# Per-head output scaling of the mLSTM moved into the iterations of the sparse attention on the Vector engine, with the counts and conditions around it

A Trainium2 kernel in raw Bass, reviewed for correctness before it was run.

## The reference

~~~python
import jax, jax.numpy as jnp
from jax import lax
import numpy as np
import math
D_MODEL = 1024
BATCH = 1
SEQ = 512
DEPTH = 2
N_A_LAYERS = DEPTH // 2
N_B_LAYERS = DEPTH - N_A_LAYERS
CHUNK = 128
GMLP_WIDTH = 2 * D_MODEL
GMLP_GROUPS = 16
GMLP_GROUP_DIM = GMLP_WIDTH // GMLP_GROUPS
N_HEADS = 16
HEAD_DIM = D_MODEL // N_HEADS
Q_BLOCK = 128
FFN_HIDDEN = -(-8 * D_MODEL // (3 * 256)) * 256
EPS = 1e-6
def rms_norm(x, g):
    xf = x.astype(jnp.float32)
    y = xf * lax.rsqrt(jnp.mean(xf * xf, axis=-1, keepdims=True) + EPS)
    return (y * g.astype(jnp.float32)).astype(x.dtype)
def layer_norm(x, g, b):
    xf = x.astype(jnp.float32)
    mu = jnp.mean(xf, axis=-1, keepdims=True)
    xc = xf - mu
    y = xc * lax.rsqrt(jnp.mean(xc * xc, axis=-1, keepdims=True) + EPS)
    return (y * g.astype(jnp.float32) + b.astype(jnp.float32)).astype(x.dtype)
def modulate(h, shift, scale):
    return h * (1 + scale[:, None, :]) + shift[:, None, :]
def swiglu(h, w_gu, w_down):
    gu = h @ w_gu
    g, u = jnp.split(gu, 2, axis=-1)
    return (jax.nn.silu(g) * u) @ w_down
def gmlp_mixer(h, w_in, b_in, ln_g, ln_b, w_s, b_s, w_out):
    B, S, _ = h.shape
    z = jax.nn.gelu(h @ w_in + b_in)
    u, v = jnp.split(z, 2, axis=-1)
    v = layer_norm(v, ln_g, ln_b)
    v = v.reshape(B, S // CHUNK, CHUNK, GMLP_GROUPS, GMLP_GROUP_DIM)
    causal = jnp.tril(jnp.ones((CHUNK, CHUNK), dtype=w_s.dtype))
    ws = w_s * causal[None]
    v = jnp.einsum('gts,bnsgc->bntgc', ws, v) + b_s.T[:, :, None]
    y = u * v.reshape(B, S, GMLP_WIDTH)
    return y @ w_out
def shared_kv(x, mod_kv, kv_norm_g, kv_w, kv_b_f, k_norm_g):
    B, S, _ = x.shape
    shift, scale = jnp.split(mod_kv, 2, axis=-1)
    h = modulate(rms_norm(x, kv_norm_g), shift, scale)
    kvf = h @ kv_w
    k = kvf[..., :D_MODEL].reshape(B, S, N_HEADS, HEAD_DIM)
    k = rms_norm(k, k_norm_g).transpose(0, 2, 1, 3)
    v = kvf[..., D_MODEL:2 * D_MODEL].reshape(B, S, N_HEADS, HEAD_DIM).transpose(0, 2, 1, 3)
    f_logit = kvf[..., 2 * D_MODEL:].astype(jnp.float32) + kv_b_f.astype(jnp.float32)
    dcum = jnp.cumsum(jax.nn.log_sigmoid(f_logit), axis=1).transpose(0, 2, 1)
    return k, v, dcum
def fox_attention(q, k, v, dcum):
    B, H, S, Dh = q.shape
    nb = S // Q_BLOCK
    qb = q.reshape(B, H, nb, Q_BLOCK, Dh).transpose(2, 0, 1, 3, 4)
    db = dcum.reshape(B, H, nb, Q_BLOCK).transpose(2, 0, 1, 3)
    kpos = jnp.arange(S)
    scale = HEAD_DIM ** -0.5
    def block(args):
        qi, di, i = args
        qpos = i * Q_BLOCK + jnp.arange(Q_BLOCK)
        logits = jnp.einsum('bhqd,bhkd->bhqk', qi, k).astype(jnp.float32) * scale
        logits = logits + di[..., :, None] - dcum[..., None, :]
        logits = jnp.where(kpos[None, :] <= qpos[:, None], logits, -jnp.inf)
        p = jax.nn.softmax(logits, axis=-1)
        return jnp.einsum('bhqk,bhkd->bhqd', p.astype(v.dtype), v)
    o = lax.map(block, (qb, db, jnp.arange(nb)))
    return o.transpose(1, 2, 0, 3, 4).reshape(B, H, S, Dh)
def fox_mixer(h, w_qg, q_norm_g, w_o, k, v, dcum):
    B, S, _ = h.shape
    qg = h @ w_qg
    q = qg[..., :D_MODEL].reshape(B, S, N_HEADS, HEAD_DIM)
    q = rms_norm(q, q_norm_g).transpose(0, 2, 1, 3)
    gate = jax.nn.sigmoid(qg[..., D_MODEL:])
    o = fox_attention(q, k, v, dcum).transpose(0, 2, 1, 3).reshape(B, S, D_MODEL)
    return (o * gate) @ w_o
def first_inputs(seed: int = 0) -> dict:
    key = jax.random.key(seed)
    ks = jax.random.split(key, 26)
    D, F, GW = D_MODEL, FFN_HIDDEN, GMLP_WIDTH
    def nrm(k, shape, scale):
        return jax.random.normal(k, shape, jnp.float32) * scale
    def gain(k, shape):
        return 1.0 + nrm(k, shape, 0.05)
    return {
        "x": nrm(ks[0], (BATCH, SEQ, D), 1.0),
        "c": nrm(ks[1], (BATCH, D), 1.0),
        "ada_w": nrm(ks[2], (DEPTH, D, 6 * D), 0.5 * D ** -0.5),
        "ada_b": nrm(ks[3], (DEPTH, 6 * D), 0.01),
        "pre_mix_g": gain(ks[4], (DEPTH, D)),
        "post_mix_g": gain(ks[5], (DEPTH, D)),
        "pre_ffn_g": gain(ks[6], (DEPTH, D)),
        "post_ffn_g": gain(ks[7], (DEPTH, D)),
        "ffn_w_gu": nrm(ks[8], (DEPTH, D, 2 * F), D ** -0.5),
        "ffn_w_down": nrm(ks[9], (DEPTH, F, D), F ** -0.5),
        "a_w_in": nrm(ks[10], (N_A_LAYERS, D, 2 * GW), D ** -0.5),
        "a_b_in": nrm(ks[11], (N_A_LAYERS, 2 * GW), 0.01),
        "a_ln_g": gain(ks[12], (N_A_LAYERS, GW)),
        "a_ln_b": nrm(ks[13], (N_A_LAYERS, GW), 0.01),
        "a_w_s": nrm(ks[14], (N_A_LAYERS, GMLP_GROUPS, CHUNK, CHUNK), 0.5 * CHUNK ** -0.5),
        "a_b_s": 1.0 + nrm(ks[15], (N_A_LAYERS, GMLP_GROUPS, CHUNK), 0.1),
        "a_w_out": nrm(ks[16], (N_A_LAYERS, GW, D), GW ** -0.5),
        "kv_ada_w": nrm(ks[17], (D, 2 * D), 0.5 * D ** -0.5),
        "kv_ada_b": nrm(ks[18], (2 * D,), 0.01),
        "kv_norm_g": gain(ks[19], (D,)),
        "kv_w": nrm(ks[20], (D, 2 * D + N_HEADS), D ** -0.5),
        "kv_b_f": jax.random.uniform(ks[21], (N_HEADS,), jnp.float32, 1.0, 5.0),
        "k_norm_g": gain(ks[22], (HEAD_DIM,)),
        "b_w_qg": nrm(ks[23], (N_B_LAYERS, D, 2 * D), D ** -0.5),
        "b_q_norm_g": gain(ks[24], (N_B_LAYERS, HEAD_DIM)),
        "b_w_o": nrm(ks[25], (N_B_LAYERS, D, D), D ** -0.5),
    }
def first_block(x, c, ada_w, ada_b, pre_mix_g, post_mix_g, pre_ffn_g, post_ffn_g,
              ffn_w_gu, ffn_w_down, a_w_in, a_b_in, a_ln_g, a_ln_b, a_w_s, a_b_s,
              a_w_out, kv_ada_w, kv_ada_b, kv_norm_g, kv_w, kv_b_f, k_norm_g,
              b_w_qg, b_q_norm_g, b_w_o):
    c_act = jax.nn.silu(c)
    k = v = dcum = None
    for layer in range(DEPTH):
        mod = c_act @ ada_w[layer] + ada_b[layer]
        sh_m, sc_m, g_m, sh_f, sc_f, g_f = jnp.split(mod, 6, axis=-1)
        h = modulate(rms_norm(x, pre_mix_g[layer]), sh_m, sc_m)
        if layer < N_A_LAYERS:
            i = layer
            y = gmlp_mixer(h, a_w_in[i], a_b_in[i], a_ln_g[i], a_ln_b[i],
                           a_w_s[i], a_b_s[i], a_w_out[i])
        else:
            j = layer - N_A_LAYERS
            y = fox_mixer(h, b_w_qg[j], b_q_norm_g[j], b_w_o[j], k, v, dcum)
        x = x + g_m[:, None, :] * rms_norm(y, post_mix_g[layer])
        h = modulate(rms_norm(x, pre_ffn_g[layer]), sh_f, sc_f)
        y = swiglu(h, ffn_w_gu[layer], ffn_w_down[layer])
        x = x + g_f[:, None, :] * rms_norm(y, post_ffn_g[layer])
        if layer == N_A_LAYERS - 1:
            k, v, dcum = shared_kv(x, c_act @ kv_ada_w + kv_ada_b, kv_norm_g,
                                   kv_w, kv_b_f, k_norm_g)
    return x
DEPTH_2 = 1
D_PLE = 256
M_HEADS = 4
M_QK = 128
M_V = 256
M_WIDTH = M_HEADS * M_V
M_CHUNK = 64
CONV_W = 4
A_HEADS = 8
A_DH = 64
A_WIDTH = A_HEADS * A_DH
IDX_HEADS = 8
IDX_DH = 64
TOPK_MAX = 256
REL_BUCKETS = 32
REL_MAX_DIST = 128
D_MIX = M_WIDTH + A_WIDTH
PROJ_SIZES = [
    M_HEADS * M_QK,
    M_HEADS * M_QK,
    M_WIDTH,
    M_WIDTH,
    M_WIDTH,
    2 * M_HEADS,
    A_WIDTH,
    A_WIDTH,
    A_WIDTH,
    A_WIDTH,
    IDX_HEADS * IDX_DH,
    IDX_DH,
    IDX_HEADS,
]
PROJ_TOTAL = int(sum(PROJ_SIZES))
SPLIT_POINTS = [int(v) for v in np.cumsum(PROJ_SIZES)[:-1]]
def rmsnorm(x, g):
    xf = x.astype(jnp.float32)
    y = xf * lax.rsqrt(jnp.mean(xf * xf, axis=-1, keepdims=True) + EPS)
    return (y * g.astype(jnp.float32)).astype(x.dtype)
def causal_dwconv(x, w):
    S = x.shape[1]
    xp = jnp.pad(x, ((0, 0), (CONV_W - 1, 0), (0, 0)))
    y = xp[:, 0:S] * w[0]
    for j in range(1, CONV_W):
        y = y + xp[:, j:j + S] * w[j]
    return y
def mlstm_chunkwise(q, k, v, log_i, log_f):
    f32 = jnp.float32
    B, S, H, Dk = q.shape
    Dv = v.shape[-1]
    L = M_CHUNK
    NC = S // L
    def to_chunks(a):
        return a.reshape((B, NC, L) + a.shape[2:]).swapaxes(0, 1)
    qc = to_chunks(q.astype(f32))
    kc = to_chunks(k.astype(f32) * (Dk ** -0.5))
    vc = to_chunks(v.astype(f32))
    ic = to_chunks(log_i.astype(f32))
    fc = to_chunks(log_f.astype(f32))
    causal = jnp.tril(jnp.ones((L, L), dtype=bool))
    def step(carry, inp):
        C, n, m = carry
        q_, k_, v_, li, lf = inp
        b = jnp.cumsum(lf, axis=1).transpose(0, 2, 1)
        li_h = li.transpose(0, 2, 1)
        D = b[:, :, :, None] - b[:, :, None, :] + li_h[:, :, None, :]
        D = jnp.where(causal, D, -jnp.inf)
        inter = b + m[:, :, None]
        m_t = jnp.maximum(inter, D.max(-1))
        s = jnp.einsum('blhd,bshd->bhls', q_, k_) * jnp.exp(D - m_t[..., None])
        w_inter = jnp.exp(inter - m_t)
        num = (jnp.einsum('bhls,bshv->blhv', s, v_)
               + w_inter.transpose(0, 2, 1)[..., None] * jnp.einsum('blhd,bhdv->blhv', q_, C))
        den = s.sum(-1) + w_inter * jnp.einsum('blhd,bhd->bhl', q_, n)
        den = jnp.maximum(jnp.abs(den), jnp.exp(-m_t))
        h = num / den.transpose(0, 2, 1)[..., None]
        b_L = b[:, :, -1]
        g = b_L[:, :, None] - b + li_h
        m_new = jnp.maximum(b_L + m, g.max(-1))
        wk = jnp.exp(g - m_new[..., None])
        decay = jnp.exp(b_L + m - m_new)
        C_new = decay[..., None, None] * C + jnp.einsum('bhs,bshd,bshv->bhdv', wk, k_, v_)
        n_new = decay[..., None] * n + jnp.einsum('bhs,bshd->bhd', wk, k_)
        return (C_new, n_new, m_new), h
    init = (jnp.zeros((B, H, Dk, Dv), f32), jnp.zeros((B, H, Dk), f32), jnp.zeros((B, H), f32))
    _, hs = lax.scan(step, init, (qc, kc, vc, ic, fc))
    return hs.swapaxes(0, 1).reshape(B, S, H, Dv)
def t5_bucket(dist):
    max_exact = REL_BUCKETS // 2
    large = max_exact + (jnp.log(jnp.maximum(dist, 1).astype(jnp.float32) / max_exact)
                         / math.log(REL_MAX_DIST / max_exact) * (REL_BUCKETS - max_exact)).astype(jnp.int32)
    large = jnp.minimum(large, REL_BUCKETS - 1)
    return jnp.where(dist < max_exact, dist, large)
def dsa_attention(q, k, v, iq, ik, iw, rel_bias):
    B, S, H, dh = q.shape
    topk = min(TOPK_MAX, S // 4)
    NB = S // Q_BLOCK
    key_pos = jnp.arange(S)
    iq = iq * (IDX_DH ** -0.5)
    iw = iw * (IDX_HEADS ** -0.5)
    def blockify(a):
        return a.reshape((B, NB, Q_BLOCK) + a.shape[2:]).swapaxes(0, 1)
    def one_block(args):
        qb, iqb, iwb, bi = args
        t = bi * Q_BLOCK + jnp.arange(Q_BLOCK)
        sc = jax.nn.relu(jnp.einsum('bthd,bsd->bths', iqb, ik))
        score = jnp.einsum('bths,bth->bts', sc, iwb).astype(jnp.float32)
        causal = key_pos[None, :] <= t[:, None]
        score = jnp.where(causal[None], score, -jnp.inf)
        _, idx = lax.top_k(score, topk)
        k_sel = jax.vmap(lambda kb, ib: kb[ib])(k, idx)
        v_sel = jax.vmap(lambda vb, ib: vb[ib])(v, idx)
        valid = idx <= t[None, :, None]
        bucket = t5_bucket(jnp.maximum(t[None, :, None] - idx, 0))
        bias = rel_bias[bucket].astype(jnp.float32).transpose(0, 1, 3, 2)
        logits = jnp.einsum('bthd,btkhd->bthk', qb, k_sel).astype(jnp.float32) * (dh ** -0.5) + bias
        logits = jnp.where(valid[:, :, None, :], logits, -jnp.inf)
        probs = jax.nn.softmax(logits, axis=-1).astype(v.dtype)
        return jnp.einsum('bthk,btkhd->bthd', probs, v_sel)
    out = lax.map(one_block, (blockify(q), blockify(iq), blockify(iw), jnp.arange(NB)))
    return out.swapaxes(0, 1).reshape(B, S, H, dh)
def second_inputs(seed: int = 0) -> dict:
    key = jax.random.key(seed)
    ks = jax.random.split(key, 16)
    f32 = jnp.float32
    x = jax.random.normal(ks[0], (BATCH, SEQ, D_MODEL), f32)
    p = jax.random.normal(ks[1], (DEPTH_2, BATCH, SEQ, D_PLE), f32)
    w_in = jax.random.normal(ks[2], (DEPTH_2, D_MODEL, PROJ_TOTAL), f32) * D_MODEL ** -0.5
    i_bias = 0.1 * jax.random.normal(ks[3], (DEPTH_2, M_HEADS), f32)
    f_bias = jnp.linspace(3.0, 6.0, M_HEADS, dtype=f32)[None] + 0.1 * jax.random.normal(ks[4], (DEPTH_2, M_HEADS), f32)
    b_gate = jnp.concatenate([i_bias, f_bias], axis=-1)
    conv_w = jax.random.normal(ks[5], (DEPTH_2, CONV_W, 2 * M_HEADS * M_QK), f32) * CONV_W ** -0.5
    w_out = jax.random.normal(ks[6], (DEPTH_2, D_MIX, D_MODEL), f32) * D_MIX ** -0.5
    norm_in = 1.0 + 0.1 * jax.random.normal(ks[7], (DEPTH_2, D_MODEL), f32)
    m_norm = 1.0 + 0.1 * jax.random.normal(ks[8], (DEPTH_2, M_WIDTH), f32)
    rel_bias = 0.5 * jax.random.normal(ks[9], (REL_BUCKETS, A_HEADS), f32)
    w_ple = jax.random.normal(ks[10], (DEPTH_2, D_PLE, D_MODEL), f32) * D_PLE ** -0.5
    w_ple_gate = jax.random.normal(ks[11], (DEPTH_2, D_MODEL, D_MODEL), f32) * D_MODEL ** -0.5
    norm_final = 1.0 + 0.1 * jax.random.normal(ks[12], (D_MODEL,), f32)
    return {"x": x, "p": p, "w_in": w_in, "b_gate": b_gate, "conv_w": conv_w, "w_out": w_out,
            "norm_in": norm_in, "m_norm": m_norm, "rel_bias": rel_bias, "w_ple": w_ple,
            "w_ple_gate": w_ple_gate, "norm_final": norm_final}
def second_block(x, p, w_in, b_gate, conv_w, w_out, norm_in, m_norm, rel_bias, w_ple, w_ple_gate, norm_final):
    B, S, _ = x.shape
    h = x
    for i in range(DEPTH_2):
        u = rmsnorm(h, norm_in[i])
        proj = u @ w_in[i]
        (m_q, m_k, m_v, m_o, m_z, m_if, a_q, a_k, a_v, a_z,
         ix_q, ix_k, ix_w) = jnp.split(proj, SPLIT_POINTS, axis=-1)
        qk = jax.nn.silu(causal_dwconv(jnp.concatenate([m_q, m_k], axis=-1), conv_w[i]))
        mq, mk = jnp.split(qk, 2, axis=-1)
        gates = (m_if + b_gate[i]).astype(jnp.float32)
        log_i = gates[..., :M_HEADS]
        log_f = jax.nn.log_sigmoid(gates[..., M_HEADS:])
        hm = mlstm_chunkwise(mq.reshape(B, S, M_HEADS, M_QK), mk.reshape(B, S, M_HEADS, M_QK),
                             m_v.reshape(B, S, M_HEADS, M_V), log_i, log_f)
        hm = hm * lax.rsqrt(jnp.mean(hm * hm, axis=-1, keepdims=True) + EPS)
        hm = hm.reshape(B, S, M_WIDTH) * m_norm[i].astype(jnp.float32)
        hm = jax.nn.sigmoid(m_o) * hm.astype(x.dtype) * jax.nn.silu(m_z)
        ha = dsa_attention(a_q.reshape(B, S, A_HEADS, A_DH), a_k.reshape(B, S, A_HEADS, A_DH),
                           a_v.reshape(B, S, A_HEADS, A_DH), ix_q.reshape(B, S, IDX_HEADS, IDX_DH),
                           ix_k, ix_w, rel_bias)
        ha = ha.reshape(B, S, A_WIDTH) * jax.nn.silu(a_z)
        h = h + jnp.concatenate([hm, ha], axis=-1) @ w_out[i]
        h = h + (p[i] @ w_ple[i]) * jax.nn.sigmoid(h @ w_ple_gate[i])
    return rmsnorm(h, norm_final)
def setup_inputs(seed=0):
    out = dict(first_inputs(seed))
    for name, value in second_inputs(seed + 1).items():
        if name != "x":
            out[name + "_2"] = value
    return out
def reference(
    x, c, ada_w, ada_b, pre_mix_g, post_mix_g, pre_ffn_g, post_ffn_g, ffn_w_gu, ffn_w_down,
    a_w_in, a_b_in, a_ln_g, a_ln_b, a_w_s, a_b_s, a_w_out, kv_ada_w, kv_ada_b, kv_norm_g, kv_w,
    kv_b_f, k_norm_g, b_w_qg, b_q_norm_g, b_w_o, p_2, w_in_2, b_gate_2, conv_w_2, w_out_2,
    norm_in_2, m_norm_2, rel_bias_2, w_ple_2, w_ple_gate_2, norm_final_2,
):
    x = first_block(
        x, c, ada_w, ada_b, pre_mix_g, post_mix_g, pre_ffn_g, post_ffn_g, ffn_w_gu, ffn_w_down,
        a_w_in, a_b_in, a_ln_g, a_ln_b, a_w_s, a_b_s, a_w_out, kv_ada_w, kv_ada_b, kv_norm_g,
        kv_w, kv_b_f, k_norm_g, b_w_qg, b_q_norm_g, b_w_o,
    )
    return second_block(
        x, p_2, w_in_2, b_gate_2, conv_w_2, w_out_2, norm_in_2, m_norm_2, rel_bias_2, w_ple_2,
        w_ple_gate_2, norm_final_2,
    )
_drawn_inputs = setup_inputs
def setup_inputs(seed=0):
    import zlib
    import numpy as np
    out = dict(_drawn_inputs(seed))
    spreads = {}
    factors = {'pre_mix_g': 2.991,
     'post_ffn_g': 2.735,
     'a_b_in': 8.0,
     'a_ln_g': 8.0,
     'a_ln_b': 48.082,
     'kv_ada_b': 7.92,
     'kv_norm_g': 3.852,
     'k_norm_g': 8.0,
     'b_q_norm_g': 6.575,
     'rel_bias_2': 3.218,
     'm_norm_2': 3.551}
    for name, (base, spread) in spreads.items():
        noise = np.random.default_rng([zlib.crc32(name.encode()), seed]).standard_normal(out[name].shape)
        drawn = base * np.exp(spread * noise) if base else spread * noise
        out[name] = __import__('jax').numpy.asarray(drawn.astype(out[name].dtype))
    for name, factor in factors.items():
        out[name] = (out[name] * factor).astype(out[name].dtype)
    return out
~~~

## The kernel before

This version passed the check below.

Parts that the change does not touch are left out, as marked.

~~~python
from contextlib import ExitStack
import numpy as np
import concourse.bass as bass
from concourse import mybir
from concourse.alu_op_type import AluOpType as ALU
F32 = mybir.dt.float32
F32R = mybir.dt.float32r
ACT = mybir.ActivationFunctionType
ds = bass.ds
P = 128
T = 512
NB = T // P
D = 1024
DC = D // P
GW = 2 * D
GC = GW // P
F = 2816
FC = F // P
NH, DH = 16, 64
MH, MQK, MV = 4, 128, 256
AH = 8
IH = 8
TOPK = 128
DPLE = 256
EPS = 1e-6
NEG = -1e30
TAKEN = -3e38
COLS = 256
KU = 4
RING = 4
REL_BUCKETS, REL_MAX_DIST = 32, 128
ADA_PE = 2
ADA_SETUP = 8
ADA_PAIRS = ADA_SETUP - 2
ADA_WIDE = 1024
ADA_WIDES = 12
ADA_SLOTS = 48
IX_STEP = 6
IX_CHUNKS = 2
V_PART = 4
TAIL = 4
UROW = 640
REL_COPIES = 32
O_MQ, O_MV, O_MO, O_MZ = 0, 1024, 2048, 3072
O_IF, O_AQ, O_AV, O_AZ, O_IXQ, O_IXK, O_IXW = 4096, 4104, 5128, 5640, 6152, 6664, 6728
# ... lines 46 to 63 left out
STAGES = [
# ... lines 65 to 84 left out
def build_program(nc, io):
    S = number_stages()
    ctx = ExitStack()
    with ctx:
        def sem(name):
            return ctx.enter_context(nc.semaphore(name))
        base = 16512
        cursor = [base]
        def place(name, shape, dt=F32, at=None):
            size = int(np.prod(shape[1:])) * 4
            if at is None:
                at = cursor[0]
                cursor[0] += (size + 31) // 32 * 32
            return nc.alloc_sbuf_tensor_at(name, shape, dt, offset=at)
        K = 1024
# ... lines 100 to 128 left out
        stats = place("stats", [P, NB, 8, 6])
        m_stat = place("m_stat", [P, 5, MH, NB], at=stat_at)
        moments = place("moments", [P, NB, 2])
        sq_at = cursor[0]
# ... lines 133 to 190 left out
        mk = place("mk", [P, MH, T], at=ph + 8 * K)
        mv = place("mv", [P, NB, MH, MV + 1], at=ph + 16 * K)
        ogate = place("ogate", [P, DC, T], at=ph + 34 * K)
        ixq = place("ixq", [P, 4, T], at=ph + 34 * K)
# ... lines 195 to 202 left out
        XW, X_IF, X_FG, X_IW = 2 * P, P, P + 32, P + 64
# ... lines 204 to 208 left out
        m_s = place("m_s", [P, 2, 1280], at=h_at + 5 * K + K // 2)
        hm = place("hm", [P, NB, MH * MV], at=h_at + 16 * K)
        dx = {
            "rb": place("dsa_rb", [P, 2, T], at=gain_at), "mb": place("dsa_mb", [P, 2, 1280], at=ph + 87 * K),
            "p": place("dsa_p", [P, 2, 1280], at=ph + 16 * K), "pT": place("dsa_pT", [P, 1280], at=ph + 26 * K),
# ... lines 214 to 221 left out
        acc = ctx.enter_context(nc.psum_tensor("acc", [P, 2, 2, T], F32))
        ms = ctx.enter_context(nc.psum_tensor("ms", [P, T], F32))
        ada_ps = ctx.enter_context(nc.psum_tensor("ada_ps", [P, T], F32))
        aux = ctx.enter_context(nc.psum_tensor("aux", [P, 2, T], F32))
# ... lines 226 to 266 left out
        hm_half = sem("hm_half")
        mix_t, p_t, bdiag_ready, gain_ps, out_ready, hm_std, hm_scaled, diag_ready, ada_first_ps, v_norm_act, ln_ready, gain_ready = (sem(n) for n in (
            "mix_t", "p_t", "bdiag_ready", "gain_ps", "out_ready", "hm_std", "hm_scaled", "diag_ready", "ada_first_ps", "v_norm_act", "ln_ready", "gain_ready"))
        for kind, a in (("fox", fx), ("dsa", dx)):
            a["rb_in"] = [sem(f"{kind}_rb_in{e}") for e in range(2)]
            for n in ("mb_ready", "s_ps", "lg_ready", "e_ready", "t_ps", "pt_act", "pt_dve", "o_ps", "o_read", "sum_read"):
                a[n] = sem(f"{kind}_{n}")
        fx.update(q=q_fox, k=k_fox, v=v_fox, pairs=NH // 2, toeplitz=False, rb_dmas=1, mb_free=None,
                  banks_free=((acc_read["act"], 2 + S["gate"].read0 + S["gate"].groups),))
        dx.update(q=aq, k=ak, v=av, pairs=AH // 2, toeplitz=True, rb_dmas=P // REL_COPIES, banks_free=(), mb_free=(m_s_ready, MH + 1))
        block = ctx.enter_context(nc.Block())
        def times(eng, n, body, unroll=False, first=0):
# ... lines 279 to 286 left out
        def slot_of(st, i, j, x):
            n = unit_no(st, i if isinstance(i, int) else 0, j, x)
            return n % RING
        def load_unit(sp, st, src, i, j, x):
# ... lines 291 to 300 left out
        def columns(w, c0, step):
            def src(i, j, k0, nk, dst):
                c = c0 + step * 2 * i + step * j
                return [(dst, w[k0 * P:(k0 + nk) * P, ds(c, COLS)].rearrange("(k p) n -> p k n", p=P))]
            return src
        src_of = {}
        def gu_src(w):
            wv = w.rearrange("(k p) (a f) -> p k a f", p=P, a=2)
            def src(i, j, k0, nk, dst):
                f0 = 256 * i + 128 * j
                return [(dst.rearrange("p k (a f) -> p k a f", a=2)[:, :, a, :], wv[:, k0:k0 + nk, a, ds(f0, P)])
                        for a in range(2)]
            return src
# ... lines 314 to 326 left out
        def ple_src(i, j, k0, nk, dst):
            w = io["w_ple"][0] if j else io["w_ple_gate"][0]
            return [(dst, w[k0 * P:(k0 + nk) * P, ds(256 * i, COLS)].rearrange("(k p) n -> p k n", p=P))]
        src_of["ple"] = ple_src
        for st in STAGES:
# ... lines 332 to 337 left out
        def landed_value(st, i, j, x):
            at = (len(st.units[0]) if j else 0) + x
            if isinstance(i, int):
                rounds = (i * st.per_body + at) // RING
            else:
# ... lines 343 to 375 left out
        CH = {"h0": 0, "y": 8, "h1": 24, "hkv": 32, "h2": 40, "og": 48, "h3": 56, "h4": 64, "mix": 72, "xg": 84, "pt": 92}
        XT = {"h0": 0, "h1": 8, "hkv": 16, "h3": 24, "h4": 32, "xg": 40}
# ... lines 378 to 381 left out
        OUT_BANKS = [[bank(0), bank(1), bank(2), bank(3)], [aux[:, 0, :], aux[:, 1, :], ms[:], ada_ps[:]]]
        GAIN_BANKS = [(aux[:, 0, :], aux[:, 1, :])] * 2 + [(ms[:], ada_ps[:]), (aux[:, 0, :], aux[:, 1, :])]
        XB_BANKS = [(bank(0), aux[:, 0, :]), (bank(1), aux[:, 1, :]), (aux[:, 0, :], aux[:, 1, :]), (ms[:], ada_ps[:])]
        XT_BANKS = [ms[:], aux[:, 0, :], aux[:, 1, :], bank(2), bank(3)]
        M_BANKS = [aux[:, 0, :], aux[:, 1, :], ada_ps[:], bank(3)]
# ... lines 387 to 389 left out
        XG_BANKS = [ms[:], ada_ps[:]]
        WIDTH = [P * (b + 1) for b in range(NB)]
        OFF = [sum(WIDTH[:b]) for b in range(NB)]
        TW = [P * (NB - s) for s in range(NB)]
        TOFF = [sum(TW[:s]) for s in range(NB)]
        T_BANKS = [(aux[:, 0, :], (0,)), (aux[:, 1, :], (1, 3)), (ms[:, T // 2:T], (2,))]
        S_BANKS = [[bank(0)[:, 0:P], bank(2)[:, 0:T // 2], bank(0)[:, P:T], bank(1)],
                   [bank(3)[:, 0:P], bank(2)[:, T // 2:T], bank(3)[:, P:T], ada_ps[:]]]
        S_PARTS = [[(0, 0), (0, 1), (1, 0), (2, 1)], [(2, 0), (1, 1), (3, 0), (3, 1)]]
        L_PARTS = [[(0, 0), (1, 0)], [(2, 0), (3, 0)], [(0, 1), (2, 1)], [(1, 1)], [(3, 1)]]
        L_ORDER = [p for part in L_PARTS for p in part]
        L_DONE = [4, 8]
        S_FREE = {(0, 0): 3, (0, 1): 6, (1, 0): 7, (2, 1): 6, (2, 0): 9, (1, 1): 10, (3, 0): 4, (3, 1): 8}
        S_READ = {(0, 0): 1, (1, 0): 3, (2, 0): 5, (3, 0): 7, (0, 1): 4, (2, 1): 4, (1, 1): 6, (3, 1): 8}
        PT_OFF = {0: 0, 1: T, 3: T + TW[1], 2: 2 * T}
# ... lines 405 to 416 left out
        def attention_pool(pool, a):
            pool.nop().then_inc(a["mb_ready"], 2)
            def body(i):
                for e in range(2):
                    h = 2 * i + e
                    pool.wait_ge(a["rb_in"][e], 16 * a["rb_dmas"] * (i + 1))
                    pool.wait_ge(a["lg_ready"], 8 * i + L_DONE[e])
                    if isinstance(h, int) and h == 1 and a["mb_free"]:
                        pool.wait_ge(*a["mb_free"])
                    for b in range(NB):
# ... lines 427 to 486 left out
                        for b in range(s, NB):
                            last = pe.transpose(out[:, c:c + P], a["p"][:, e, OFF[b] + s * P:OFF[b] + (s + 1) * P], ident[:])
                            c += P
                    last.then_inc(a["t_ps"], 1)
            def values(h):
                pe.wait_ge(a["pt_act"], h + 2)
                pe.wait_ge(a["pt_dve"], 2 * h + 4)
                pe.wait_ge(a["o_read"], h + 2)
                for b in range(NB):
                    for s in range(b + 1):
                        c = PT_OFF[s] + (b - s) * P
                        last = pe.matmul(ms[:, b * 64:b * 64 + 64], a["pT"][:, c:c + P], a["v"][:, s, h * 64:h * 64 + 64],
                                         start=s == 0, stop=s == b)
                last.then_inc(a["o_ps"], 1)
            for s, value in a["banks_free"]:
                pe.wait_ge(s, value)
            scores(0, 0)
            scores(0, 1)
            transposes(0)
            for i in range(1, a["pairs"]):
                scores(i, 0)
                values(2 * i - 2)
                transposes(2 * i - 1)
                scores(i, 1)
                values(2 * i - 1)
                transposes(2 * i)
            n = 2 * a["pairs"]
            values(n - 2)
            transposes(n - 1)
            values(n - 1)
        def attention_dve(dve, a):
            dve.nop().then_inc(a["lg_ready"], 8)
            dve.nop().then_inc(a["pt_dve"], 2)
            dve.nop().then_inc(a["o_read"], 2)
            dve.nop().then_inc(a["sum_read"], 2)
            def soft(i, part):
                for b, e in L_PARTS[part]:
                    h = 2 * i + e
                    if b == 0:
                        dve.wait_ge(a["mb_ready"], h + 3)
                        dve.wait_ge(a["t_ps"], 3 * h + 3)
                    dve.wait_ge(a["s_ps"], 8 * i + S_READ[b, e])
                    dve.memset(spacer[:, 4 * e + b:4 * e + b + 1], 0.0)
                    cols = slice(OFF[b], OFF[b] + WIDTH[b])
                    dve.tensor_tensor_reduce(a["p"][:, e, cols], S_BANKS[e][b], a["mb"][:, e, cols], -1.0, 3e38,
                                             ALU.add, ALU.min, negmax[:, e, b:b + 1]).then_inc(a["lg_ready"], 1)
            def copies(h, e):
                dve.wait_ge(a["o_ps"], h + 1)
                for n, s in ((0, 0), (2, 2)):
                    dve.wait_ge(a["t_ps"], 3 * h + 7 + n)
                    dve.tensor_copy(a["pT"][:, PT_OFF[s]:PT_OFF[s] + TW[s]], T_BANKS[n][0][:, 0:TW[s]]).then_inc(a["pt_dve"], 1)
                dve.reciprocal(rowinv[:, e, :], rowsum[:, e, :]).then_inc(a["sum_read"], 1)
                dve.drain()
            def outputs(h, e):
                dve.wait_ge(a["o_ps"], h + 2)
                dve.tensor_tensor(a["o"][:, :, ds(h * 64, 64)], ms[:, 0:NB * 64].rearrange("p (b d) -> p b d", b=NB),
                                  rowinv[:, e, :].unsqueeze(2).broadcast_to([P, NB, 64]), ALU.mult).then_inc(a["o_read"], 1)
            def first():
                for part in range(4):
                    soft(0, part)
                copies(0, 0)
                soft(0, 4)
            def step(i):
                soft(i, 0)
                outputs(2 * i - 2, 0)
                copies(2 * i - 1, 1)
                soft(i, 1)
                soft(i, 2)
                outputs(2 * i - 1, 1)
                soft(i, 3)
                copies(2 * i, 0)
                soft(i, 4)
            def last(n):
                outputs(n - 2, 0)
                copies(n - 1, 1)
                outputs(n - 1, 1)
            attention_loop(dve, a, first, step, last)
        def lead(eng, name, split, epilogue, following, unroll=False, started=False):
            st = S[name]
            def body(i):
                if not (started and isinstance(i, int) and i == 0):
                    split(eng, st, i, 1)
                epilogue(st, i, 0)
                split(eng, st, i + 1, 0)
                epilogue(st, i, 1)
            first = 1 if started and st.iters > 1 else 0
            if first:
                body(0)
            times(eng, st.iters - 1, body, unroll or st.per_body % RING != 0, first)
            if not (started and st.iters == 1):
                split(eng, st, st.iters - 1, 1)
            epilogue(st, st.iters - 1, 0)
            if following:
                split(eng, S[following], 0, 0, slice(0, 2) if S[following].wide else slice(None))
            epilogue(st, st.iters - 1, 1)
        def lead_ple(eng, split, epilogue):
            st = S["ple"]
            for i in range(st.iters):
                split(eng, st, i, 1)
                if i + 1 < st.iters:
                    split(eng, st, i + 1, 0)
                epilogue(st, i, 0)
                epilogue(st, i, 1)
# ... lines 590 to 615 left out
        def _(sp):
# ... lines 617 to 632 left out
            sp.wait_ge(ada_ready, ADA_SETUP - ADA_PAIRS)
            sp.dma_start(b_in[:], io["a_b_in"][0:1, GW:2 * GW].broadcast_to([P, GW])).then_inc(b_in_in, 16)
            sp.wait_ge(par_t, 3)
            sp.wait_ge(ada_first_ps, 1)
            sp.dma_start(ws_raw[:], io["a_w_s"][0].rearrange("g t s -> t g s")).then_inc(ws_in, 16)
            sp.dma_start(q_bias[:].rearrange("p g t -> p (g t)"),
                         io["a_b_s"][0].rearrange("g t -> (g t)").rearrange("(a n) -> a n", a=1).broadcast_to([P, GW])) \
                .then_inc(q_bias_in, 16)
            def par(dst, src, s):
# ... lines 642 to 656 left out
            load_out("mlp_out", {(0, 4): 16, (0, 6): 17, (1, 0): 18, (1, 2): 19})
            load_stage(sp, "gu0", lambda i, j: ada_slot_load(sp, 20 + 2 * i + j), unroll=True)
            load_out("down0", {(0, 4 + n): 42 + n for n in range(6)})
            load_stage(sp, "k")
# ... lines 661 to 667 left out
            load_group(sp, "fox_out", 0, 0)
            attention_sp(sp, fx, lambda h: [(slice(0, P), io["fox_nd"][ds(h, 1), :].broadcast_to([P, T]))])
            load_stage(sp, "fox_out", skip=1)
            load_stage(sp, "gu1")
# ... lines 672 to 680 left out
            for h in range(AH):
                st = S["mz"]
                load_unit(sp, st, src_of["mz"], h // 4, h // 2 % 2, h % 2)
                sp.dma_start(io["rel_u"][h:h + 1, 0:REL_COPIES, :], row_u[h:h + 1, :].unsqueeze(1).broadcast_to([1, REL_COPIES, UROW])) \
                    .then_inc(rel_u_out, 16)
            load_stage(sp, "az")
# ... lines 687 to 689 left out
            def shifted_rows(h):
                return [(slice(r, r + REL_COPIES), bass.AP(io["rel_u"].tensor, h * P * UROW + P - 1 - r, [[UROW - 1, REL_COPIES], [1, T]]))
                        for r in range(0, P, REL_COPIES)]
            attention_sp(sp, dx, shifted_rows)
            load_stage(sp, "mix_out", skip=1)
            sp.wait_ge(dx["lg_ready"], 4 * AH + 8)
            sp.dma_start(p_in[:], io["p_2"][0, 0].rearrange("(b p) d -> p b d", p=P)).then_inc(p_landed, 16)
            sp.wait_ge(x_ready, 16)
            sp.dma_start(gain_row[:], io["norm_final_2"].rearrange("(a d) -> a d", a=1).broadcast_to([P, D])).then_inc(p_landed, 16)
            load_stage(sp, "ple")
            for b in range(NB):
# ... lines 701 to 704 left out
        def _(act):
# ... lines 706 to 821 left out
            def epi_v(st, i, j):
                act.wait_ge(v_added, 2 * i + j + 1)
                part = v[:, :, ds(COLS * (2 * i + j), COLS)]
                act.activation(part, part, ACT.Gelu_apprx_tanh).then_inc(v_gelu, 1)
                ada_slot_load(act, 2 * i + j + 1)
# ... lines 827 to 894 left out
            lead(act, "v", split_hi, v_epilogue, "q", unroll=True)
            hi_chunks("h2", DC, hh, free=lambda k: S["q"].unit0 - (k < KU) + RING)
            lead(act, "q", split_hi, head_norm_epilogue(q_fox, 8), "gate", unroll=True)
            def func_epilogue(dst, func):
# ... lines 899 to 947 left out
            def mv_epilogue(st, i, j):
                wait_sums(act, st, i, j)
                act.activation(mv[:, :, 2 * i + j, 0:MV], sums_tok(j), ACT.Copy).then_inc(acc_read["act"], 1)
            lead(act, "mv", split_hi, mv_epilogue, "aqk", unroll=True)
            act.activation(mk[:], mk[:], ACT.Copy, scale=MQK ** -0.5).then_inc(mk_scaled, 1)
# ... lines 953 to 975 left out
            def decays(h):
                act.wait_ge(gb_ready, h + 2)
                act.wait_ge(m_s_ready, h + 1)
                for s in range(NB):
                    bias = mt[:, 0, s, ds(h, 1)]
                    ins = act.activation(m_e[:, TOFF[s]:TOFF[s] + P], tmp[:, 1, s * P:(s + 1) * P], ACT.Exp, bias=bias)
                    if s < NB - 1:
# ... lines 983 to 987 left out
            def head_squares(h):
                act.wait_ge(r_ready, h + 1)
                for b in range(NB):
                    if b == NB // 2:
                        act.wait_ge(hm_half, h + 1)
                    act.activation(tmp[:, 2 + b // 2, (b % 2) * MV:(b % 2 + 1) * MV], M_BANKS[b][:, 0:MV],
                                         ACT.Square, scale=m_stat[:, 1, ds(h, 1), b:b + 1].rearrange("p a b -> p (a b)"),
                                         accum_out=m_stat[:, 2, ds(h, 1), b:b + 1].rearrange("p a b -> p (a b)"))
                    if b % 2:
                        act.drain()
# ... lines 998 to 1000 left out
            for h in range(MH):
                head_squares(h)
                if h + 3 < MH:
                    decays(h + 3)
            act.activation(m_stat[:, 3], m_stat[:, 2], ACT.Sqrt, bias=eps[:], scale=1.0 / MV).then_inc(hm_std, 1)
            attention_act(act, dx)
            hi_chunks("mix", 12, mix_hi)
# ... lines 1008 to 1030 left out
        def _(pool):
# ... lines 1032 to 1136 left out
            pool.wait_ge(dmask_ready, 1)
            attention_pool(pool, dx)
            lo_chunks("mix", 12, mix_hi, mix_lo)
            def mix_epilogue(st, i, j):
# ... lines 1141 to 1149 left out
        def _(pe):
# ... lines 1151 to 1353 left out
            WS_BANKS = [aux[:, 0, :], aux[:, 1, :], ms[:], ada_ps[:]]
            R_BANKS = [aux[:, 0, :], aux[:, 1, :], ms[:], aux[:, 0, :]]
# ... lines 1356 to 1398 left out
            XS = [xs_mlp, xs_down, xs_fox, xs_down]
            gemm_out(0, "mlp_out", lambda k, b: y_hi[:, k, tokens_of(b)], lambda k, b: y_lo[:, b, k * P:(k + 1) * P], h_ready, CH["y"],
                     mixing_beside, free=((mix_read, GC), (ada_col, ADA_SETUP - ADA_PAIRS + 4)), apart=True)
            gemm("gu0", hh, hl, h_ready, CH["h1"], unroll=True, before_chunk=wide_beside(20), n=0)
# ... lines 1403 to 1456 left out
            for k in range(DC):
                to_features(fx["o"], k, og_ps, CH["og"] + k, CH["og"])
            gemm_out(2, "fox_out", lambda k, b: og_hi[:, k, tokens_of(b)], lambda k, b: og_lo[:, k, tokens_of(b)], h_ready, CH["og"])
            gemm("gu1", hh, hl, h_ready, CH["h3"], n=2)
            def last_gain(g, k):
# ... lines 1462 to 1514 left out
            gemm("az", hh, hl, h_ready, CH["h4"], unroll=True)
            pe.wait_ge(acc_read["act"], S["az"].read0 + S["az"].groups + 2)
            def head_products(h):
                pe.wait_ge(m_s_ready, h + 1)
                for s in range(NB):
                    ins = pe.matmul(qk_part(s), mk[:, h, s * P:(s + 1) * P], mq[:, h, s * P:T],
                                    start=True, stop=True)
                ins.then_inc(qk_ps, 1)
            def head_values(h, e):
                pe.wait_ge(m_s_ready, h + 2)
                pe.wait_ge(hm_ready, h + 1)
                pe.wait_ge(hm_sq, 2 * h + 1)
                for b in range(NB):
                    for s in range(b + 1):
                        w = m_s[:, e, TOFF[s] + (b - s) * P:TOFF[s] + (b - s + 1) * P]
                        ins = pe.matmul(M_BANKS[b][:, 0:MV + 1], w, mv[:, s, h, :], start=s == 0, stop=s == b)
                ins.then_inc(num_ps, 1)
            pe.wait_ge(mk_scaled, 1)
            head_products(0)
            head_gates(1)
            for h in range(MH):
                if h + 1 < MH:
                    head_products(h + 1)
                if h + 2 < MH:
                    head_gates(h + 2)
                head_values(h, h % 2)
            pe.wait_ge(hm_ready, MH + 1)
            pe.wait_ge(hm_sq, 2 * MH + 1)
            attention_pe(pe, dx)
            pe.wait_ge(dx["o_read"], AH + 2)
            pe.wait_ge(hm_scaled, 1)
            def mix_chunk(k):
                if k < DC:
                    to_features(hm, k, mix_t, CH["mix"] + k, CH["mix"])
                else:
                    to_features(dx["o"], k - DC, mix_t, CH["mix"] + k, CH["mix"])
            mix_chunk(0)
            mix_chunk(1)
            def mix_beside(i, j, k):
                if (i, j) == (0, 0) and k + 2 < S["mix_out"].kchunks[0]:
                    mix_chunk(k + 2)
            def x_chunks(i, j):
                g = 2 * i + j
                for k in range(max(2 * g - 2, 0), 2 * g + (2 if g == S["mix_out"].groups - 1 else 0)):
                    pe.wait_ge(acc_read["dve"], S["mix_out"].read0 + k // 2 + 3)
                    if k >= 2:
                        pe.wait_ge(t_ready, CH["xg"] + k - 1)
                    for b in range(NB):
                        ins = pe.transpose(XG_BANKS[k % 2][:, b * P:(b + 1) * P], x_tok[:, b, k * P:(k + 1) * P], ident[:])
                    ins.then_inc(xt_ps, 1)
            gemm("mix_out", mix_hi, mix_lo, h_ready, CH["mix"], x_chunks, unroll=True,
                 before_chunk=mix_beside)
            pe.wait_ge(p_landed, 32)
            for k in range(2):
                for b in range(NB):
                    ins = pe.transpose(aux[:, k, b * P:(b + 1) * P], p_in[:, b, k * P:(k + 1) * P], ident[:])
                ins.then_inc(p_t, 1)
            gemm("ple", hh, hl, h_ready, CH["xg"], second=(pt_hi, pt_lo, h_ready, CH["pt"]))
        @block.vector
        def _(dve):
            dve.nop().then_inc(acc_read["dve"], 2)
# ... lines 1576 to 1605 left out
            def ada_finish(step, par, summed):
                dve.wait_ge(ada_sum, summed)
                dve.tensor_tensor(mod[:, ds(2 * step, 2)], ada_ps[:, 2 * par:2 * par + 2], par_a[:, ds(2 * step, 2)], ALU.add) \
                    .then_inc(ada_col, 1)
            def inverse_deviation(n):
                dve.wait_ge(std_ready, n + 1)
                dve.reciprocal(small[:, 4:8], small[:, 0:NB])
                dve.drain()
            def free_tmp(c):
# ... lines 1615 to 1634 left out
            def gain_diagonal(gain, gate_col):
                dve.tensor_tensor(bcol[:], gate_col, gain, ALU.mult)
                dve.drain()
                dve.tensor_tensor(gain_row[:].rearrange("p (k n) -> p k n", k=DC), ident[:].unsqueeze(1).broadcast_to([P, DC, P]),
                                  bcol[:].unsqueeze(2).broadcast_to([P, DC, P]), ALU.mult).then_inc(bdiag_ready, 1)
            def gain_copy(n):
                dve.wait_ge(gain_ps, n + 1)
# ... lines 1642 to 1657 left out
            def output_tail(n, name, dst, col, shift=None, keep=False):
                def update(b):
# ... lines 1660 to 1662 left out
                    dve.wait_ge(std_ready, 1 + NB * n + b + 1)
                    dve.reciprocal(r, small[:, b:b + 1])
                    dve.drain()
                    for g in range(2):
# ... lines 1667 to 1671 left out
                def scale(b):
                    r = small[:, 4 + b:5 + b]
                    dve.wait_ge(xstd_ready, NB * n + b + 1)
                    dve.drain()
                    dve.reciprocal(r, small[:, b:b + 1])
                    dve.drain()
                    dve.tensor_scalar(dst[:, b, :], x_tok[:, b, :], r, None, ALU.mult).then_inc(xn_dve, 1)
                def invert(b):
                    dve.wait_ge(xstd_ready, NB * n + b + 1)
                    dve.reciprocal(small[:, 4 + b:5 + b], small[:, b:b + 1]).then_inc(xinv_ready, 1)
                def features(b):
                    c = CH[name] + 2 * b
# ... lines 1684 to 1718 left out
            for s in range(ADA_PE, ADA_SETUP):
                if s == ADA_PE + 2:
                    inverse_deviation(0)
                    dve.tensor_tensor(inv_diag[:], ident[:].unsqueeze(1).broadcast_to([P, NB, P]),
                                      small[:, 4:8].unsqueeze(2).broadcast_to([P, NB, P]), ALU.mult).then_inc(diag_ready, 1)
                if s == ADA_PE + 3:
                    for n, (dst, r) in enumerate(((par_a, 112), (par_b, 104), (par_c, 74))):
# ... lines 1726 to 1753 left out
            def v_epilogue(st, i, j):
# ... lines 1755 to 1760 left out
                c = COLS * (2 * i + j)
                dve.tensor_tensor(v[:, :, c:c + COLS], sums_tok(j), b_in[:, c:c + COLS].unsqueeze(1).broadcast_to([P, NB, COLS]),
                                  ALU.add).then_inc(acc_read["dve"], 1)
                dve.drain().then_inc(v_added, 1)
# ... lines 1765 to 1782 left out
            dve.wait_ge(ln_std, 1)
            dve.reciprocal(small[:, 4:8], small[:, 0:NB])
            dve.drain()
            dve.scalar_tensor_tensor(ln_shift[:], moments[:, :, 0], -1.0, small[:, 4:8], ALU.mult, ALU.mult)
# ... lines 1787 to 1791 left out
            def mixed_pair(p):
                for g in (2 * p, 2 * p + 1):
# ... lines 1794 to 1796 left out
                    dve.scalar_tensor_tensor(tmp[:, c % 4, :].rearrange("p (b t) -> p b t", b=NB), aux[:, g % 2, :].rearrange("p (b t) -> p b t", b=NB),
                                             par_c[:, 34 + g:35 + g], q_bias[:, g:g + 1, :].broadcast_to([P, NB, P]),
                                             ALU.mult, ALU.add).then_inc(mix_read, 1)
                dve.wait_ge(acc_read["act"], S["mlp_u"].read0 + p + 3)
# ... lines 1801 to 1816 left out
            def gated(st, l, i, j):
# ... lines 1818 to 1822 left out
                dve.drain()
                dve.tensor_copy(act_hi[:, ds(f, 1), :], tmp[:, 2 + j:3 + j, :]).then_inc(a_hi, 1)
            def gu0_epilogue(st, i, j):
                ada_slot(20 + 2 * i + j)
# ... lines 1827 to 1838 left out
            def head_norm(dst, gain, c0):
                for k in range(DC):
                    c = c0 + k
                    dve.wait_ge(hstd, c + 1)
                    dve.reciprocal(tmp[:, c % 2, :], tmp[:, c % 2, :])
                    dve.drain()
                    dve.scalar_tensor_tensor(dst[:, k, :], dst[:, k, :], gain, tmp[:, c % 2, :], ALU.mult, ALU.mult).then_inc(kq_ready, 1)
            dve.tensor_scalar(qgain[:], par_c[:, 33:34], DH ** -0.5, None, ALU.mult)
            head_norm(k_fox, par_c[:, 32:33], 0)
            def log_forget(f, ab, low, total, n):
# ... lines 1849 to 1854 left out
                rows_n = low.shape[0]
                dve.tensor_tensor_scan(total, ones[0:rows_n, 0:1].broadcast_to([rows_n, T]), low, 0.0, ALU.mult, ALU.add)
                dve.drain()
            dve.wait_ge(f_ps, 1)
# ... lines 1859 to 1865 left out
            head_norm(q_fox, qgain[:], 8)
            attention_dve(dve, fx)
            for k in range(DC):
                c = CH["og"] + k
# ... lines 1870 to 1887 left out
            for m, c in enumerate((X_IF, X_FG)):
                dve.tensor_copy(sq[0:MH, m, :], aux[c - P:c - P + MH, 1, :])
            dve.memset(mv[:, :, :, MV:MV + 1], 1.0)
            dve.memset(xpad[:, :, 0:3], 0.0).then_inc(xpad_zero, 1)
            dve.drain().then_inc(xw_read, 1)
# ... lines 1893 to 1955 left out
            dve.drain()
            dve.tensor_tensor(gate_row[0:MH, :], run_max, sq[0:MH, 1, :], ALU.add).then_inc(fg_ready, 1)
            dve.nop().then_inc(gb_ready, 1)
            dve.wait_ge(mt_ps, 1)
            dve.tensor_copy(mt[:].rearrange("p n b h -> p (n b h)"), ada_ps[:, 0:2 * NB * MH]).then_inc(mt_ready, 1)
            dve.drain()
            def head_decays(h):
                dve.wait_ge(gb_ps, h + 1)
                dve.wait_ge(m_e_ready, h + 1)
                dve.tensor_copy(tmp[:, 0, :], ms[:])
                dve.drain()
                dve.tensor_tensor(tmp[:, 1, :].rearrange("p (b t) -> p b t", b=NB), tmp[:, 0, :].rearrange("p (b t) -> p b t", b=NB),
                                  tri_t[:].unsqueeze(1).broadcast_to([P, NB, P]), ALU.add).then_inc(gb_ready, 1)
            def head_weights(h, e):
                dve.wait_ge(m_e_ready, h + 2)
                dve.wait_ge(qk_ps, h + 2)
                for s in range(NB):
                    ins = dve.tensor_tensor(m_s[:, e, TOFF[s]:TOFF[s] + TW[s]], qk_part(s), m_e[:, TOFF[s]:TOFF[s] + TW[s]], ALU.mult)
                ins.then_inc(m_s_ready, 1)
            def head_outputs(h):
                dve.wait_ge(num_ps, h + 2)
                den = m_stat[:, 0, ds(h, 1), :].rearrange("p a b -> p (a b)")
                for b in range(NB):
                    dve.scalar_tensor_tensor(den[:, b:b + 1], M_BANKS[b][:, MV:MV + 1], -1.0, mt[:, 1, b, h:h + 1], ALU.mult, ALU.max)
                dve.drain()
                for b in range(NB):
                    dve.tensor_tensor(den[:, b:b + 1], den[:, b:b + 1], M_BANKS[b][:, MV:MV + 1], ALU.max)
                dve.drain()
                dve.reciprocal(m_stat[:, 1, ds(h, 1), :].rearrange("p a b -> p (a b)"), den).then_inc(r_ready, 1)
                for b in (2, 3, 0, 1):
                    if b == 0:
                        dve.drain().then_inc(hm_half, 1)
                        dve.wait_ge(hm_sq, 2 * h + 2)
                    ins = dve.tensor_copy(hm[:, b, h * MV:(h + 1) * MV], M_BANKS[b][:, 0:MV])
                ins.then_inc(hm_ready, 1)
            dve.nop().then_inc(hm_ready, 1)
            dve.nop().then_inc(m_s_ready, 1)
            head_decays(0)
            head_weights(0, 0)
            head_decays(1)
            head_weights(1, 1)
            for h in range(MH):
                if h + 2 < MH:
                    head_decays(h + 2)
                head_outputs(h)
                if h + 2 < MH:
                    head_weights(h + 2, h % 2)
            def head_scales():
                dve.wait_ge(hm_std, 1)
                dve.reciprocal(m_stat[:, 4], m_stat[:, 3])
                dve.drain()
                dve.tensor_tensor(m_stat[:, 4], m_stat[:, 4], m_stat[:, 1], ALU.mult)
                dve.drain()
                for b in range(NB):
                    part = hm[:, b, :].rearrange("p (h d) -> p h d", h=MH)
                    ins = dve.tensor_tensor(part, part, m_stat[:, 4, :, b].unsqueeze(2).broadcast_to([P, MH, MV]), ALU.mult)
                ins.then_inc(hm_scaled, 1)
            head_scales()
            attention_dve(dve, dx)
            for k in range(12):
                c = CH["mix"] + k
                free_tmp(c)
                dve.wait_ge(mix_t, k + 1)
                if k < 8:
                    dve.scalar_tensor_tensor(tmp[:, c % 4, :], aux[:, k % 2, :], par_c[:, 66 + k:67 + k], ogate[:, k, :],
                                             ALU.mult, ALU.mult).then_inc(t_ready, 1)
                else:
                    dve.tensor_tensor(tmp[:, c % 4, :], aux[:, k % 2, :], az[:, k - 8, :], ALU.mult).then_inc(t_ready, 1)
            st = S["mix_out"]
            def x_chunk(k):
                c = CH["xg"] + k
                free_tmp(c)
                dve.wait_ge(xt_ps, XT["xg"] + k + 1)
                dve.tensor_copy(tmp[:, c % 4, :], XG_BANKS[k % 2]).then_inc(t_ready, 1)
            for g in range(st.groups):
                wait_sums(dve, st, g // 2, g % 2)
                part = x_tok[:, :, g * COLS:(g + 1) * COLS]
                dve.tensor_tensor(part, part, sums_tok(g % 2), ALU.add).then_inc(acc_read["dve"], 1)
                for k in range(max(2 * g - 2, 0), 2 * g):
                    x_chunk(k)
            x_chunk(DC - 2)
            x_chunk(DC - 1)
            for k in range(2):
                dve.wait_ge(p_t, k + 1)
                c = CH["pt"] + k
                free_tmp(c)
                dve.tensor_copy(tmp[:, c % 4, :], aux[:, k, :]).then_inc(t_ready, 1)
            st = S["ple"]
            for i in range(st.iters):
# ... lines 2045 to 2057 left out
INPUTS = ["x", "c", "ada_w", "ada_b", "pre_mix_g", "post_mix_g", "pre_ffn_g", "post_ffn_g", "ffn_w_gu", "ffn_w_down", "a_w_in",
# ... lines 2059 to 2061 left out
def kernel(**inputs):
# ... lines 2063 to 2068 left out
    for name, a in arrays.items():
        io[name.removesuffix("_2") if name in ("w_ple_2", "w_ple_gate_2") else name] = \
            nc.dram_tensor(f"in_{name}", a.shape, F32, kind="ExternalInput").ap()
    io["out"] = nc.dram_tensor("out", (1, T, D), F32, kind="ExternalOutput").ap()
    io["fox_nd"] = nc.dram_tensor("fox_nd", (NH, T), F32, kind="Internal").ap()
    io["rel_u"] = nc.dram_tensor("rel_u", (AH, P, UROW), F32, kind="Internal").ap()
# ... lines 2075 to 2078 left out
~~~

## The change

The scaling of `hm` by each head's inverse deviation used to run as one block on the Vector engine before the second attention began. The change cuts it into four token blocks and gives `attention_dve` a `beside` hook that runs one block at the end of each head pair, so the work fills gaps while the Vector engine waits for other engines. The shared factor `m_stat[:, 4]` is computed on the first call, which is the one with a Python integer index. The Tensor engine then waits for `NB` increments of `hm_scaled` before it transposes `hm`.

~~~diff
--- before.py
+++ after.py
@@ -513,9 +513,9 @@
             n = 2 * a["pairs"]
             values(n - 2)
             transposes(n - 1)
             values(n - 1)
-        def attention_dve(dve, a):
+        def attention_dve(dve, a, beside=lambda i: None):
             dve.nop().then_inc(a["lg_ready"], 8)
             dve.nop().then_inc(a["pt_dve"], 2)
             dve.nop().then_inc(a["o_read"], 2)
             dve.nop().then_inc(a["sum_read"], 2)
@@ -545,8 +545,9 @@
                 for part in range(4):
                     soft(0, part)
                 copies(0, 0)
                 soft(0, 4)
+                beside(0)
             def step(i):
                 soft(i, 0)
                 outputs(2 * i - 2, 0)
                 copies(2 * i - 1, 1)
@@ -555,8 +556,9 @@
                 outputs(2 * i - 1, 1)
                 soft(i, 3)
                 copies(2 * i, 0)
                 soft(i, 4)
+                beside(i)
             def last(n):
                 outputs(n - 2, 0)
                 copies(n - 1, 1)
                 outputs(n - 1, 1)
@@ -1541,9 +1543,9 @@
             pe.wait_ge(hm_ready, MH + 1)
             pe.wait_ge(hm_sq, 2 * MH + 1)
             attention_pe(pe, dx)
             pe.wait_ge(dx["o_read"], AH + 2)
-            pe.wait_ge(hm_scaled, 1)
+            pe.wait_ge(hm_scaled, NB)
             def mix_chunk(k):
                 if k < DC:
                     to_features(hm, k, mix_t, CH["mix"] + k, CH["mix"])
                 else:
@@ -1982,9 +1984,9 @@
                     dve.tensor_tensor(den[:, b:b + 1], den[:, b:b + 1], M_BANKS[b][:, MV:MV + 1], ALU.max)
                 dve.drain()
                 dve.reciprocal(m_stat[:, 1, ds(h, 1), :].rearrange("p a b -> p (a b)"), den).then_inc(r_ready, 1)
                 for b in (2, 3, 0, 1):
-                    if b == 0:
+                    if isinstance(b, int):
                         dve.drain().then_inc(hm_half, 1)
                         dve.wait_ge(hm_sq, 2 * h + 2)
                     ins = dve.tensor_copy(hm[:, b, h * MV:(h + 1) * MV], M_BANKS[b][:, 0:MV])
                 ins.then_inc(hm_ready, 1)
@@ -1999,20 +2001,18 @@
                     head_decays(h + 2)
                 head_outputs(h)
                 if h + 2 < MH:
                     head_weights(h + 2, h % 2)
-            def head_scales():
-                dve.wait_ge(hm_std, 1)
-                dve.reciprocal(m_stat[:, 4], m_stat[:, 3])
-                dve.drain()
-                dve.tensor_tensor(m_stat[:, 4], m_stat[:, 4], m_stat[:, 1], ALU.mult)
-                dve.drain()
-                for b in range(NB):
-                    part = hm[:, b, :].rearrange("p (h d) -> p h d", h=MH)
-                    ins = dve.tensor_tensor(part, part, m_stat[:, 4, :, b].unsqueeze(2).broadcast_to([P, MH, MV]), ALU.mult)
-                ins.then_inc(hm_scaled, 1)
-            head_scales()
-            attention_dve(dve, dx)
+            def head_scale(b):
+                if isinstance(b, int):
+                    dve.wait_ge(hm_std, 1)
+                    dve.reciprocal(m_stat[:, 4], m_stat[:, 3])
+                    dve.drain()
+                    dve.tensor_tensor(m_stat[:, 4], m_stat[:, 4], m_stat[:, 1], ALU.mult)
+                    dve.drain()
+                part = hm[:, ds(b, 1), :].rearrange("p a (h d) -> p (a h) d", h=MH)
+                dve.tensor_tensor(part, part, m_stat[:, 4, :, ds(b, 1)].broadcast_to([P, MH, MV]), ALU.mult).then_inc(hm_scaled, 1)
+            attention_dve(dve, dx, head_scale)
             for k in range(12):
                 c = CH["mix"] + k
                 free_tmp(c)
                 dve.wait_ge(mix_t, k + 1)
~~~

## The check

The check is the build for the chip, then a run in the instruction-level simulator with its race detector on. The run must end, and the outputs must be finite and agree with the reference within bounds. The ways it can end:

A. it passes
B. a data race: two accesses to the same memory (SBUF, PSUM or DRAM) that nothing orders, a PSUM bank conflict among them
C. a semaphore race: a wait that different increments can meet, or an increment or clear that is not ordered with a wait and can change what the wait sees
D. deadlock or hang: instructions wait on each other for ever, whether the build finds the cycle, the simulator stops, or the run times out
E. NaN or inf turns up in an output or on the way
F. wrong values: finite, but they differ from the reference by more than the check allows
G. a read of memory that was never written or still holds another tile's data, or an access out of bounds
H. the build refuses the kernel: no space, an operand or instruction that the hardware rules do not allow, or a check of the builder such as low-precision accumulation
I. the chip stops the program with an error

## The review, before the run

**Scaling hook, counts.** `first()` calls `beside(0)` and `step(i)` calls `beside(i)`. For `dx`, `pairs=AH // 2` is 4, so the hook runs for 0..3, once per token block. Each call ends in `.then_inc(hm_scaled, 1)`, which gives 4, and the Tensor engine waits for `NB` = 4. The Fox call keeps the empty default.

**Scaling hook, data.** `m_stat[:, 4]` is built after `dve.wait_ge(hm_std, 1)`, with a drain after the reciprocal and another after the product. If the loop is dynamic, only block 0 builds it. If it is unrolled, rebuilding gives the same values. `hm` already had to survive the whole attention, so its region is not shared with attention buffers. The stat region must now stay intact through the attention as well. No visible attention step writes it, though some placements are not shown.

**Lost early wait.** The Vector engine used to wait for `hm_std` before attention. Its first attention writes now follow `s_ps` from the Tensor engine, which itself passed `pe.wait_ge(hm_sq, 2 * MH + 1)`. ACT's squares are therefore still ordered before them. `Sqrt` precedes `attention_act` on ACT, so `hm_std` cannot block for ever.

**Shapes.** `hm[:, ds(b, 1), :]` regrouped as `p (a h) d` is [128, 4, 256]. `m_stat[:, 4, :, ds(b, 1)]` is [128, 4, 1] and broadcasts to the same shape. The dynamic slices resemble those already in `outputs`.

**`head_outputs`, the place that deserves least trust.** The condition here also changed, from `if b == 0:` to `if isinstance(b, int):`. The loop is `for b in (2, 3, 0, 1)`, so the new condition is true on all four trips.

The old protocol split the four banks between two readers:
- The Vector engine copied banks 2 and 3 while ACT squared banks 0 and 1.
- The Vector engine then drained, raised `hm_half`, waited for `hm_sq >= 2 * h + 2`, and copied banks 0 and 1.
- ACT waited for `hm_half >= h + 1` before squaring banks 2 and 3.

Head 0 under the new code:
- At b=2 the Vector engine raises `hm_half` to 1 before it has copied anything, then waits for `hm_sq >= 2`.
- The Tensor engine's waits of `2 * h + 1` and `2 * MH + 1` imply an initial count of 1 and two increments per head. The value 2 therefore means that ACT has finished banks 0 and 1.
- At that moment ACT's `act.wait_ge(hm_half, h + 1)` is already met, so ACT squares `M_BANKS[2]`.
- The same event releases the Vector engine's copy of `M_BANKS[2]`, so the two reads start almost together. Nothing orders them, nor the two reads of `M_BANKS[3]`.

For later heads the wait is weaker still. `hm_half` rises by 4 per head, so head 1's threshold of 2 is met during head 0.

Both accesses are reads on all 128 partitions, so the values are not in dispute. The Trainium skill's "PSUM — Partial Sum Buffer" page nevertheless counts a ScalarE read and a VectorE read of one bank and quadrant as a collision. The two semaphores in the old code serve mainly to prevent it. A detector that includes bank conflicts should report `ada_ps` (`M_BANKS[2]`) first, before the second attention begins.

**Deadlock.** `hm_half` is raised before the wait, and ACT's first half needs only `r_ready`. No cycle appears.

**Reuse of the banks by the Tensor engine.** `head_values` still waits for `hm_ready` and `hm_sq`, which follow both readers. No write overlaps a read.

**Semaphore race.** Only the Vector engine raises `hm_half`, in order, and nothing shown clears it.

**Numerics.** The same products are formed in the same precision.

The remaining doubt is whether the detector reports two reads of one bank. If it does not, the rest looks sound.

Chances: A 0.14, B 0.76, C 0.03, D 0.02, E 0.01, F 0.01, G 0.01, H 0.01, I 0.01.

Forecast: B

## The result

The version failed with a data race.

~~~text
PsumBankConflict: PSUM bank conflict (core 0): Activation READ(ada_ps) and the earlier DVE READ(ada_ps) both use PSUM bank 5, partitions 0-31, and nothing orders them: the earlier instruction is DVE instruction #1106 and engine Activation is only synchronized with DVE instructions through #1105. Two engines may not access one 2048-byte PSUM bank within the same 32-partition quadrant at the same time, reads included and whether or not their bytes overlap (here partitions 0-127 on DVE and 0-127 on Activation): the bank is one single-ported RAM per partition and the hardware does not arbitrate. On trn2 the NEFF runs to completion and NRT reports TRAINIUM_NC_ERROR_TYPE_PSUM_COLLISION (NRT_EXEC_COMPLETED_WITH_ERR, code 1004), a colliding read can return corrupted data and a colliding Activation or DVE write is mostly dropped; measured for every pairing of a PE write, an Activation read or write and a DVE read or write in one block, clean across quadrants and across banks. Order the two with a semaphore wait, or put them on different banks. (neuron-cc's scheduler fences such pairs, in a pass concourse does not run; Tile serializes the accesses to each PSUM bank.)
Prior Instruction I-16756 : DVE TensorCopy wait:S[hm_sq]>=2 out=[dt.float32@hm_150_set+2048:[[4096, 128], [1, 256]]] in=[dt.float32@ada_ps_set:[[512, 128], [1, 256]]] 
Current Instruction I-2806 : ACT Activation wait:S[hm_half]>=1 out=[dt.float32@tmp_81_set+1536:[[2048, 128], [1, 256]], dt.float32@m_stat_75_set+34:[[80, 128], [1, 1]]] in=[dt.float32@ada_ps_set:[[512, 128], [1, 256]], 0, dt.float32@m_stat_75_set+18:[[80, 128], [1, 1]], 0] func=ActivationFunctionType.Square 
~~~

## The repair

A later version passed the same check. Against the failing version:

~~~diff
--- before.py
+++ after.py
@@ -1979,19 +1979,19 @@
                 den = m_stat[:, 0, ds(h, 1), :].rearrange("p a b -> p (a b)")
                 for b in range(NB):
                     dve.scalar_tensor_tensor(den[:, b:b + 1], M_BANKS[b][:, MV:MV + 1], -1.0, mt[:, 1, b, h:h + 1], ALU.mult, ALU.max)
                 dve.drain()
                 for b in range(NB):
                     dve.tensor_tensor(den[:, b:b + 1], den[:, b:b + 1], M_BANKS[b][:, MV:MV + 1], ALU.max)
                 dve.drain()
                 dve.reciprocal(m_stat[:, 1, ds(h, 1), :].rearrange("p a b -> p (a b)"), den).then_inc(r_ready, 1)
                 for b in (2, 3, 0, 1):
-                    if isinstance(b, int):
+                    if b == 0:
                         dve.drain().then_inc(hm_half, 1)
                         dve.wait_ge(hm_sq, 2 * h + 2)
                     ins = dve.tensor_copy(hm[:, b, h * MV:(h + 1) * MV], M_BANKS[b][:, 0:MV])
                 ins.then_inc(hm_ready, 1)
             dve.nop().then_inc(hm_ready, 1)
             dve.nop().then_inc(m_s_ready, 1)
             head_decays(0)
             head_weights(0, 0)
             head_decays(1)
~~~

## Why

**The line.** In `head_outputs` the guard on the handshake with ACT became `if isinstance(b, int):`. The loop is `for b in (2, 3, 0, 1)`, a Python tuple, so the test is true on all four trips. Its body holds the drain that raises `hm_half` and the wait on `hm_sq`. Before the change it ran once per head, at `b == 0`, after the copies of banks 2 and 3.

**What the handshake did.** VectorE copied `M_BANKS[2]` and `M_BANKS[3]` while ACT squared banks 0 and 1. The drain then showed that both copies were finished and raised `hm_half`. ACT's `act.wait_ge(hm_half, h + 1)`, placed at `b == NB // 2`, held its squares of banks 2 and 3 until then.

**Order of events in the failing version, head 0.**
1. VectorE issues the reciprocal that raises `r_ready`. ACT starts squaring banks 0 and 1.
2. VectorE enters the loop at b=2. It drains and raises `hm_half` to 1 before it has copied anything.
3. It waits for `hm_sq >= 2`, then copies `M_BANKS[2]`, which is `ada_ps`.
4. ACT reaches b=2, finds `hm_half >= 1` already met, and reads `ada_ps` too.

**The tool's operands name the same pair.**
- The VectorE copy writes `hm` at offset 2048. With 1024 elements per token block that is b=2, h=0, and its wait is `S[hm_sq]>=2`, which is 2·0+2.
- The ACT square writes `tmp` at 1536, which is row 3, column 0, so b=2. Its accumulator is `m_stat` at 34 = 2·16 + 0·4 + 2, so h=0 and b=2.
- ACT is synchronized through VectorE #1105, and the copy is #1106. That fits an increment placed just before the copy.

**Later heads.** `hm_half` now rises by 4 per head, while ACT's threshold rises by 1. Head 1 needs 2, which head 0 has already supplied. The run stopped on head 0, so later heads are worked out from the code and not run.

**The repair.** One line, `if b == 0:`, restores the condition. The drain again follows the copies of banks 2 and 3, and `hm_half` again rises once per head, matching `h + 1`. It also puts the `hm_sq` wait back in front of the copies of banks 0 and 1 only. This is a cure: the two reads of `M_BANKS[2]`, and those of `M_BANKS[3]`, are ordered again, and the detector is not bypassed.

**Not involved.** The `beside` hook, `head_scale` with its own `isinstance(b, int)`, and `pe.wait_ge(hm_scaled, NB)` are unchanged in the repaired version, which passes. Moving the scaling was not the fault.

**Not settled.** The lines that raise `hm_sq`, its starting count included, are left out. That `hm_sq >= 2` means ACT has finished banks 0 and 1 is inferred from the thresholds of the waits. The message does not depend on it, because it reports only that no order holds ACT's read behind the copy.

## On a chip

It can do harm on trn2. The Trainium skill's "PSUM — Partial Sum Buffer" page reports that a ScalarE read and a VectorE read of one bank and quadrant at the same time raise `PSUM_COLLISION` (status 1004) and mostly return wrong data. The tool message names the same error and says that a colliding read can return corrupted data. Whether the two reads overlap in time in this kernel was not run on a chip, though the code appears to release both at about the same moment.

## The review in hindsight

The review was right in letter, bank and head. The deciding step was to evaluate the new condition over `for b in (2, 3, 0, 1)`, find it "true on all four trips", and then replay head 0: "At b=2 the Vector engine raises `hm_half` to 1 before it has copied anything". It named `ada_ps` as the first bank to be reported, as the tool did.

One sentence is too mild: "Both accesses are reads on all 128 partitions, so the values are not in dispute." The same skill page that the review cites says that colliding reads mostly return wrong data. On a chip both the copied `hm` and the sum of squares could therefore be wrong, and that remark holds at most for the simulator's values.

The starting count of `hm_sq` was inferred from wait thresholds, and the review said so.

## What to carry to other kernels

When a condition around a semaphore increment changes, list the loop's actual values and count how often the increment now fires and which accesses come before it. An increment that means "this engine has finished with these banks" must wait until the last of those accesses has completed, and its total per trip must match the step of the waiter's threshold. Two reads of one PSUM bank and 32-partition quadrant by ScalarE and VectorE need that order as much as a read and a write do.
